# A change to a kernel

A Trainium2 kernel in Tile. Each change is traced through the code before it is run; then its result is given, and at the end why.

## The inputs

From the reference program:

~~~python
D_MODEL = 1024
BATCH = 1
SEQ = 512
DEPTH = 1
RET_HEADS = 8
RET_DK = 128
RET_DV = 256
RET_CHUNK = 128
ROPE_BASE = 10000.0
CONV_CH = D_MODEL
CONV_WIDTH = 31
D_FF = 2816
LN_EPS = 1e-5
QK_W = RET_HEADS * RET_DK
V_W = RET_HEADS * RET_DV
SPLIT_POINTS = tuple(int(p) for p in np.cumsum([QK_W, QK_W, V_W, V_W, CONV_CH, CONV_CH, D_MODEL]))
IN_W = 2 * QK_W + 2 * V_W + 2 * CONV_CH + 2 * D_MODEL
kernel_name = "hybrid_retention_conformer_macaron_deepnorm"
_first_inputs = setup_inputs
_narrow_inputs = setup_inputs
~~~

The reference program's inputs, by name, type and shape:

~~~text
x: float32 [1, 512, 1024]
ffn1_w_gate: float32 [1, 1024, 2816]
ffn1_w_up: float32 [1, 1024, 2816]
ffn1_w_down: float32 [1, 2816, 1024]
ln1_g: float32 [1, 1024]
ln1_b: float32 [1, 1024]
w_in: float32 [1, 1024, 10240]
b_in: float32 [1, 10240]
ret_gn_g: float32 [1, 2048]
conv_k: float32 [1, 31, 1, 1024]
conv_b: float32 [1, 1024]
conv_ln_g: float32 [1, 1024]
conv_ln_b: float32 [1, 1024]
w_ret_o: float32 [1, 2048, 1024]
w_conv_o: float32 [1, 1024, 1024]
w_out: float32 [1, 1024, 1024]
ln2_g: float32 [1, 1024]
ln2_b: float32 [1, 1024]
ffn2_w_gate: float32 [1, 1024, 2816]
ffn2_w_up: float32 [1, 1024, 2816]
ffn2_w_down: float32 [1, 2816, 1024]
ln3_g: float32 [1, 1024]
ln3_b: float32 [1, 1024]
~~~

## The kernel

This version passes the check below.

~~~python
from contextlib import ExitStack
import concourse.bass as bass
import concourse.tile as tile
from concourse import mybir
from concourse.masks import make_identity
from concourse._compat import with_exitstack
F32 = mybir.dt.float32
F32R = mybir.dt.float32r
AF = mybir.ActivationFunctionType
ALU = mybir.AluOpType
PSUM = bass.MemoryType.PSUM
DRAM = bass.MemoryType.DRAM
P = 128
S = 512
D = 1024
FF = 2816
H = 8
KD = D // P
ST = S // P
NF = FF // P
TAPS = 31
PAD = TAPS - 1
EPS = 1e-5
ALPHA = 2.0 ** 0.25
KR = 4
C_BIN = 0
C_CK = C_BIN + 80
C_CB = C_CK + 8 * TAPS
C_CG = C_CB + 8
C_CLB = C_CG + 8
C_GN = C_CLB + 8
NV = C_GN + 16
T_Q, T_K, T_V, T_G, T_A, T_B, T_R, T_C = 0, 8, 16, 32, 48, 56, 64, 72
@with_exitstack
def block_kernel(ctx, tc, ap, out):
    nc = tc.nc
    const = ctx.enter_context(tc.tile_pool(name="const", bufs=1))
    wpool = ctx.enter_context(tc.tile_pool(name="wpool", bufs=4))
    xpool = ctx.enter_context(tc.tile_pool(name="xpool", bufs=1))
    psum = ctx.enter_context(tc.tile_pool(name="psum", bufs=4, space=PSUM))
    dram = ctx.enter_context(tc.tile_pool(name="dram", bufs=1, space=DRAM))
    def pair():
        return psum.tile([P, 1024], F32, name="ps", tag="ps")
    def split(hi, lo, src):
        nc.scalar.copy(hi, src)
        nc.vector.tensor_tensor(lo, src, hi.bitcast(F32), op=ALU.subtract)
    def load_unit(src):
        raw = wpool.tile([P, 2048], F32, name="raw", tag="raw", bufs=2)
        nc.sync.dma_start(raw, src)
        parts = []
        for i in range(2):
            hi = wpool.tile([P, 1024], F32R, name="whi", tag="whi")
            lo = wpool.tile([P, 1024], F32R, name="wlo", tag="wlo")
            split(hi, lo, raw[:, i * 1024:(i + 1) * 1024])
            parts.append((hi, lo))
        return parts
    def mm3(ps, w, x, wsl, xsl, first, last):
        (wh, wl), (xh, xl) = w, x
        nc.tensor.matmul(ps, wh[wsl], xh[xsl], start=first, stop=False)
        nc.tensor.matmul(ps, wh[wsl], xl[xsl], start=False, stop=False)
        nc.tensor.matmul(ps, wl[wsl], xh[xsl], start=False, stop=last)
    xh = xpool.tile([P, KD, S], F32R, name="xh")
    xl = xpool.tile([P, KD, S], F32R, name="xl")
    vec = const.tile([P, NV], F32, name="vec")
    ident = const.tile([P, P], F32, name="ident")
    make_identity(nc, ident)
    mhalf = const.tile([P, ST], F32, name="mhalf")
    nc.gpsimd.memset(mhalf, -0.5)
    scratch1 = dram.tile([ST, P, D], F32, name="scratch1")
    scratch2 = dram.tile([ST, P, D], F32, name="scratch2")
    def vcol(i):
        return vec[:, i:i + 1]
    def feat_proj(ps, w, col):
        for k in range(KD):
            sl = (slice(None), slice(col + k * P, col + (k + 1) * P))
            mm3(ps, w, (xh, xl), sl, (slice(None), k, slice(None)), k == 0, k == KD - 1)
    def layer_norm(lnp, acc, res, res_scale, eps, row, dst, transposed):
        gb = lnp.tile([P, D], F32, name="ln_g", tag="ln_g")
        bb = lnp.tile([P, D], F32, name="ln_b", tag="ln_b")
        nc.sync.dma_start(gb, ap["ln"][row:row + 1, :].partition_broadcast(P))
        nc.sync.dma_start(bb, ap["ln"][row + 1:row + 2, :].partition_broadcast(P))
        for st in range(ST):
            r = lnp.tile([P, D], F32, name="ln_r", tag="ln_r", bufs=2)
            nc.sync.dma_start(r, res[st])
            y = lnp.tile([P, D], F32, name="ln_y", tag="ln_y", bufs=2)
            tot = lnp.tile([P, 1], F32, name="ln_s", tag="ln_s", bufs=4)
            nc.vector.scalar_tensor_tensor(y, r, res_scale, acc[st], op0=ALU.mult, op1=ALU.add, accum_out=tot)
            nmu = lnp.tile([P, 1], F32, name="ln_m", tag="ln_m", bufs=4)
            nc.vector.tensor_scalar_mul(nmu, tot, -1.0 / D)
            ssq = lnp.tile([P, 1], F32, name="ln_q", tag="ln_q", bufs=4)
            nc.scalar.activation(r, y, AF.Square, bias=nmu, accum_out=ssq)
            var = lnp.tile([P, 1], F32, name="ln_v", tag="ln_v", bufs=4)
            nc.vector.tensor_scalar(var, ssq, 1.0 / D, eps, op0=ALU.mult, op1=ALU.add)
            rstd = lnp.tile([P, 1], F32, name="ln_i", tag="ln_i", bufs=4)
            nc.gpsimd.tensor_tensor(rstd, var, mhalf[:, 0:1], op=ALU.pow)
            nc.vector.scalar_tensor_tensor(y, y, nmu, gb, op0=ALU.add, op1=ALU.mult)
            nc.vector.scalar_tensor_tensor(y, y, rstd, bb, op0=ALU.mult, op1=ALU.add)
            nc.sync.dma_start(dst[st], y)
            if transposed:
                tp = pair()
                for k in range(KD):
                    nc.tensor.transpose(tp[:, k * P:(k + 1) * P], y[:, k * P:(k + 1) * P], ident)
                tp3 = tp.rearrange("p (k s) -> p k s", s=P)
                sl = slice(st * P, (st + 1) * P)
                split(xh[:, :, sl], xl[:, :, sl], tp3)
    def token_proj(nk, parts_of, w_of):
        acc = [pair() for _ in range(ST)]
        def step(k, st, a, w):
            (ah, al), (wh, wl) = a, w
            sl = slice(st * P, (st + 1) * P)
            for x, ws in ((ah, (wh, wl)), (al, (wh,))):
                for wi, wx in enumerate(ws):
                    for hf in range(2):
                        nc.tensor.matmul(
                            acc[st][:, hf * 512:(hf + 1) * 512], x[:, sl], wx[:, hf * 512:(hf + 1) * 512],
                            start=(k == 0 and x is ah and wi == 0),
                            stop=(k == nk - 1 and x is al),
                        )
        for k in range(nk - KR):
            a, w = parts_of(k), w_of(k)
            for st in range(ST):
                step(k, st, a, w)
        tail = [(k, parts_of(k), w_of(k)) for k in range(nk - KR, nk)]
        for st in range(ST):
            for k, a, w in tail:
                step(k, st, a, w)
        return acc
    def unit_rows(dr):
        cache = {}
        def get(k):
            if k // 2 not in cache:
                cache[k // 2] = load_unit(dr[k // 2])
            return cache[k // 2][k % 2]
        return get
    def ffn(w_gu, w_dn, res, row, dst, transposed):
        with tc.tile_pool(name="ffn", bufs=2) as fp:
            h = [fp.tile([P, S], F32, name=f"h{ft}", tag="h", bufs=NF) for ft in range(NF)]
            for ft in range(NF):
                g_w, u_w = load_unit(w_gu[ft])
                ps = pair()
                feat_proj(ps[:, :S], g_w, 0)
                feat_proj(ps[:, S:], u_w, 0)
                sg = fp.tile([P, S], F32, name="sg")
                nc.scalar.activation(sg, ps[:, :S], AF.Silu)
                nc.vector.tensor_tensor(h[ft], ps[:, S:], sg, op=ALU.mult)
            def parts_of(k):
                hh = fp.tile([P, S], F32R, name="hh", bufs=KR + 1)
                hl = fp.tile([P, S], F32R, name="hl", bufs=KR + 1)
                split(hh, hl, h[k])
                return hh, hl
            acc = token_proj(NF, parts_of, unit_rows(w_dn))
            layer_norm(fp, acc, res, 2.0 * ALPHA, 4.0 * EPS, row, dst, transposed)
    with tc.tile_pool(name="xin", bufs=KD) as xp:
        for k in range(KD):
            xr = xp.tile([P, S], F32, name="xr")
            nc.sync.dma_start(xr, ap["xT"][:, k, :])
            split(xh[:, k, :], xl[:, k, :], xr)
    nc.sync.dma_start(vec, ap["vec"])
    ffn(ap["w1gu"], ap["w1dn"], ap["x"], 0, scratch1, True)
    w_in = ap["w_in"]
    with ExitStack() as mix:
        mp = mix.enter_context(tc.tile_pool(name="mix", bufs=1))
        cv = mp.tile([P, KD, S], F32, name="cv")
        def tok():
            return mp.tile([P, S], F32, name="z", tag="z", bufs=16)
        z = []
        with ExitStack() as hd:
            hp_ = hd.enter_context(tc.tile_pool(name="heads", bufs=1))
            cs = hp_.tile([P, 2, S], F32, name="cs")
            nc.sync.dma_start(cs, ap["cs"])
            conv_todo = []
            def conv_gen(i, up):
                c = cv[:, i, :]
                nc.vector.tensor_scalar(c, up[:, 0:S], vcol(C_CK + i * TAPS), vcol(C_CB + i), op0=ALU.mult, op1=ALU.add)
                for t in range(1, TAPS):
                    yield
                    nc.vector.scalar_tensor_tensor(c, up[:, t:t + S], vcol(C_CK + i * TAPS + t), c, op0=ALU.mult, op1=ALU.add)
            def conv_some(n):
                while n > 0 and conv_todo:
                    try:
                        next(conv_todo[0])
                    except StopIteration:
                        conv_todo.pop(0)
                    n -= 1
            for i in range(KD):
                b_w, a_w = load_unit(w_in[i])
                ps = pair()
                feat_proj(ps[:, :S], b_w, 0)
                feat_proj(ps[:, S:], a_w, 0)
                sgb = hp_.tile([P, S], F32, name="sgb", tag="t1", bufs=2)
                nc.scalar.activation(sgb, ps[:, :S], AF.Sigmoid, bias=vcol(C_BIN + T_B + i))
                up = hp_.tile([P, PAD + S], F32, name="up", bufs=3)
                nc.gpsimd.memset(up[:, :PAD], 0.0)
                nc.vector.scalar_tensor_tensor(up[:, PAD:], ps[:, S:], vcol(C_BIN + T_A + i), sgb, op0=ALU.add, op1=ALU.mult)
                conv_todo.append(conv_gen(i, up))
                conv_some(10)
            for hp in range(H // 2):
                base = 8 + 6 * hp
                qk = []
                for which, t0 in enumerate((T_Q, T_K)):
                    ws = load_unit(w_in[base + which])
                    ps = pair()
                    for j in range(2):
                        feat_proj(ps[:, j * S:(j + 1) * S], ws[j], 0)
                    for j in range(2):
                        pj = ps[:, j * S:(j + 1) * S]
                        bcol = C_BIN + t0 + 2 * hp + j
                        rc = hp_.tile([P, S], F32, name="rc", tag="t1", bufs=2)
                        rs = hp_.tile([P, S], F32, name="rs", tag="t2", bufs=2)
                        nc.scalar.activation(rs[0:64], pj[64:128], AF.Identity, bias=vec[64:128, bcol:bcol + 1])
                        nc.scalar.activation(rs[64:128], pj[0:64], AF.Identity, bias=vec[0:64, bcol:bcol + 1])
                        nc.vector.scalar_tensor_tensor(rc, pj, vcol(bcol), cs[:, 0, :], op0=ALU.add, op1=ALU.mult)
                        nc.vector.tensor_tensor(rs, rs, cs[:, 1, :], op=ALU.mult)
                        nc.vector.tensor_tensor(rc, rc, rs, op=ALU.add)
                        rh = hp_.tile([P, S], F32R, name="rh", tag="rh", bufs=4)
                        rl = hp_.tile([P, S], F32R, name="rl", tag="rl", bufs=4)
                        split(rh, rl, rc)
                        qk.append((rh, rl))
                    conv_some(10)
                bv = hp_.tile([P, 512], F32, name="bv", bufs=1)
                nc.sync.dma_start(bv, ap["b_v"][hp:hp + 1, :].partition_broadcast(P))
                vps = [pair(), pair()]
                for kk in range(2):
                    ws = load_unit(w_in[base + 2 + kk])
                    for k4 in range(4):
                        k = kk * 4 + k4
                        wh, wl = ws[k4 // 2]
                        csl = slice((k4 % 2) * 512, (k4 % 2) * 512 + 512)
                        for st in range(ST):
                            o = vps[st // 2][:, (st % 2) * 512:(st % 2) * 512 + 512]
                            ssl = slice(st * P, (st + 1) * P)
                            nc.tensor.matmul(o, xh[:, k, ssl], wh[:, csl], start=(k == 0), stop=False)
                            nc.tensor.matmul(o, xh[:, k, ssl], wl[:, csl], start=False, stop=False)
                            nc.tensor.matmul(o, xl[:, k, ssl], wh[:, csl], start=False, stop=(k == KD - 1))
                    conv_some(10)
                v = []
                for st in range(ST):
                    o = vps[st // 2][:, (st % 2) * 512:(st % 2) * 512 + 512]
                    vf = hp_.tile([P, 512], F32, name="vf", tag="t1", bufs=2)
                    nc.vector.tensor_tensor(vf, o, bv, op=ALU.add)
                    vh = hp_.tile([P, 512], F32R, name="vh", tag="vh", bufs=4)
                    vl = hp_.tile([P, 512], F32R, name="vl", tag="vl", bufs=4)
                    split(vh, vl, vf)
                    v.append((vh, vl))
                sg = []
                for kk in range(2):
                    ws = load_unit(w_in[base + 4 + kk])
                    ps = pair()
                    for j in range(2):
                        feat_proj(ps[:, j * S:(j + 1) * S], ws[j], 0)
                    for j in range(2):
                        g = hp_.tile([P, S], F32, name="g", tag="g", bufs=4)
                        nc.scalar.activation(g, ps[:, j * S:(j + 1) * S], AF.Silu, bias=vcol(C_BIN + T_G + 4 * hp + 2 * kk + j))
                        sg.append(g)
                    conv_some(10)
                for j in range(2):
                    hh = 2 * hp + j
                    q, k_ = qk[j], qk[2 + j]
                    mask = hp_.tile([P, S], F32, name="mask", bufs=1)
                    nc.sync.dma_start(mask, ap["mask"][hh])
                    ph = hp_.tile([P, 1280], F32R, name="ph")
                    pl = hp_.tile([P, 1280], F32R, name="pl")
                    off, offs = 0, []
                    for jj in range(2):
                        ps = pair()
                        for jb in (2 * jj, 2 * jj + 1):
                            n = S - jb * P
                            o = ps[:, (jb % 2) * 512:(jb % 2) * 512 + n]
                            mm3(o, k_, q, (slice(None), slice(jb * P, (jb + 1) * P)), (slice(None), slice(jb * P, S)), True, True)
                            pf = hp_.tile([P, S], F32, name="pf", tag="t2", bufs=2)
                            nc.vector.tensor_tensor(pf[:, :n], o, mask[:, :n], op=ALU.mult)
                            split(ph[:, off:off + n], pl[:, off:off + n], pf[:, :n])
                            offs.append(off)
                            off += n
                    rp = pair()
                    stats = hp_.tile([P, ST, 6], F32, name="gst", bufs=2)
                    mv = hp_.tile([P, ST, 2], F32, name="gmv", bufs=2)
                    for ib in range(ST):
                        o = rp[:, ib * 256:(ib + 1) * 256]
                        for jb in range(ib + 1):
                            psl = (slice(None), slice(offs[jb] + (ib - jb) * P, offs[jb] + (ib - jb + 1) * P))
                            mm3(o, (ph, pl), v[jb], psl, (slice(None), slice(j * 256, (j + 1) * 256)), jb == 0, jb == ib)
                        nc.vector.bn_stats(stats[:, ib, :], o)
                        nc.vector.bn_aggr(mv[:, ib, :], stats[:, ib, :])
                    rstd = hp_.tile([P, ST], F32, name="grs", bufs=2)
                    nmr = hp_.tile([P, ST], F32, name="gnm", bufs=2)
                    nc.vector.tensor_scalar_add(rstd, mv[:, :, 1], EPS)
                    nc.gpsimd.tensor_tensor(rstd, rstd, mhalf, op=ALU.pow)
                    nc.vector.scalar_tensor_tensor(nmr, mv[:, :, 0], -1.0, rstd, op0=ALU.mult, op1=ALU.mult)
                    rn = hp_.tile([P, ST, 256], F32, name="rn", bufs=1)
                    for ib in range(ST):
                        nc.scalar.activation(rn[:, ib, :], rp[:, ib * 256:(ib + 1) * 256], AF.Identity,
                                             bias=nmr[:, ib:ib + 1], scale=rstd[:, ib:ib + 1])
                    tp = pair()
                    for e in range(2):
                        for ib in range(ST):
                            nc.tensor.transpose(tp[:, e * 512 + ib * P:e * 512 + (ib + 1) * P], rn[:, ib, e * P:(e + 1) * P], ident)
                    for e in range(2):
                        i = 2 * hh + e
                        z.append(tok())
                        nc.vector.scalar_tensor_tensor(z[i], tp[:, e * 512:(e + 1) * 512], vcol(C_GN + i), sg[2 * j + e], op0=ALU.mult, op1=ALU.mult)
                    conv_some(10)
            conv_some(10 ** 6)
        lp = mix.enter_context(tc.tile_pool(name="late", bufs=1))
        acc = [pair() for _ in range(4)]
        w_of = unit_rows(ap["w_ret"])
        for k in range(16):
            zh = lp.tile([P, S], F32R, name="zh", bufs=2)
            zl = lp.tile([P, S], F32R, name="zl", bufs=2)
            split(zh, zl, z[k])
            w = w_of(k)
            for dt in range(KD):
                mm3(acc[dt // 2][:, (dt % 2) * 512:(dt % 2) * 512 + 512], w, (zh, zl),
                    (slice(None), slice(dt * P, (dt + 1) * P)), (slice(None), slice(None)), k == 0, k == 15)
        rt = [tok() for _ in range(KD)]
        for i in range(KD):
            nc.scalar.copy(rt[i], acc[i // 2][:, (i % 2) * S:(i % 2) * S + S])
        stats = lp.tile([P, ST, 2, 6], F32, name="cst")
        mv = lp.tile([P, ST, 2], F32, name="cmv")
        for st in range(ST):
            tp = pair()
            for i in range(KD):
                nc.tensor.transpose(tp[:, i * P:(i + 1) * P], cv[:, i, st * P:(st + 1) * P], ident)
            for hf in range(2):
                nc.vector.bn_stats(stats[:, st, hf, :], tp[:, hf * 512:(hf + 1) * 512])
            nc.vector.bn_aggr(mv[:, st, :], stats[:, st, :, :])
        rstd = lp.tile([P, ST], F32, name="crs")
        nc.vector.tensor_scalar_add(rstd, mv[:, :, 1], EPS)
        nc.gpsimd.tensor_tensor(rstd, rstd, mhalf, op=ALU.pow)
        bc = lp.tile([P, 2, ST, P], F32, name="cbc", tag="ln_y", bufs=2)
        nc.vector.tensor_copy(bc[:, 0], mv[:, :, 0:1].to_broadcast([P, ST, P]))
        nc.vector.tensor_copy(bc[:, 1], rstd.unsqueeze(2).to_broadcast([P, ST, P]))
        mr = pair()
        for a in range(2):
            for st in range(ST):
                nc.tensor.transpose(mr[:, a * 512 + st * P:a * 512 + (st + 1) * P], bc[:, a, st, :], ident)
        ch = lp.tile([P, KD, S], F32R, name="ch")
        cl = lp.tile([P, KD, S], F32R, name="cl")
        for i in range(KD):
            c = cv[:, i, :]
            nc.vector.tensor_tensor(c, c, mr[:, :512], op=ALU.subtract)
            nc.vector.tensor_tensor(c, c, mr[:, 512:], op=ALU.mult)
            nc.scalar.activation(c, c, AF.Silu, bias=vcol(C_CLB + i), scale=vcol(C_CG + i))
            split(ch[:, i, :], cl[:, i, :], c)
        sc = [tok() for _ in range(KD)]
        for i in range(KD):
            ws = load_unit(w_in[32 + i])
            ps = pair()
            feat_proj(ps[:, :S], ws[0], 0)
            feat_proj(ps[:, S:], ws[1], 0)
            sr = lp.tile([P, S], F32, name="sr", bufs=2)
            nc.scalar.activation(sr, ps[:, :S], AF.Sigmoid, bias=vcol(C_BIN + T_R + i))
            nc.scalar.activation(sc[i], ps[:, S:], AF.Sigmoid, bias=vcol(C_BIN + T_C + i))
            nc.vector.tensor_tensor(rt[i], rt[i], sr, op=ALU.mult)
        m = []
        for u in range(4):
            ws = load_unit(ap["w_conv"][u])
            ps = pair()
            for j in range(2):
                i = 2 * u + j
                o = ps[:, j * S:(j + 1) * S]
                for k in range(KD):
                    mm3(o, ws[j], (ch, cl), (slice(None), slice(k * P, (k + 1) * P)), (slice(None), k, slice(None)), k == 0, k == KD - 1)
                mf = lp.tile([P, S], F32, name="mf", tag="sr", bufs=2)
                nc.vector.tensor_tensor(mf, o, sc[i], op=ALU.mult)
                nc.vector.tensor_tensor(mf, mf, rt[i], op=ALU.add)
                m.append((xh[:, i, :], xl[:, i, :]))
                split(*m[i], mf)
        acc = token_proj(KD, lambda k: m[k], unit_rows(ap["w_out"]))
        layer_norm(lp, acc, scratch1, ALPHA, EPS, 2, scratch2, True)
    ffn(ap["w2gu"], ap["w2dn"], scratch2, 4, out, False)
_OUT_SHAPE = (1, S, D)
def _constants(np):
    f = np.float32
    half = P // 2
    freqs = (f(10000.0) ** (-(np.arange(half, dtype=f) / f(half)))).astype(f)
    ang = (np.arange(S, dtype=f)[:, None] * freqs[None, :]).astype(f)
    cos = np.cos(ang.astype(np.float64)).astype(f).T
    sin = np.sin(ang.astype(np.float64)).astype(f).T
    cs = np.stack([np.concatenate([cos, cos]), np.concatenate([-sin, sin])], axis=1)
    log_g = np.log(f(1.0) - np.exp2(f(-5.0) - np.arange(H, dtype=f)).astype(f)).astype(np.float64)
    diff = np.arange(S)[None, :] - np.arange(P)[:, None]
    mask = np.where(diff[None] >= 0, np.exp(np.maximum(diff, 0)[None] * log_g[:, None, None]), 0.0) * P ** -0.5
    return np.ascontiguousarray(cs, f), np.ascontiguousarray(mask, f)
def _layout(np, i):
    def feat(w, n):
        kt = w.shape[0] // P
        return w.reshape(kt, P, n, P).transpose(2, 1, 0, 3).reshape(n, P, kt * P)
    def rows(w):
        return w.reshape(-1, 2, P, D).transpose(0, 2, 1, 3).reshape(-1, P, 2 * D)
    def two(a, b):
        return np.concatenate([a, b], axis=2)
    o = {}
    x = i["x"][0]
    o["x"] = x.reshape(ST, P, D)
    o["xT"] = x.T.reshape(KD, P, S).transpose(1, 0, 2)
    for n in ("1", "2"):
        o[f"w{n}gu"] = two(feat(i[f"ffn{n}_w_gate"][0], NF), feat(i[f"ffn{n}_w_up"][0], NF))
        o[f"w{n}dn"] = rows(i[f"ffn{n}_w_down"][0])
    w = i["w_in"][0]
    t = feat(w, 80)
    units = [two(t[T_B:T_B + 8], t[T_A:T_A + 8])]
    wv = w[:, T_V * P:T_G * P].reshape(2, 4, P, 4, 512)
    for hp in range(H // 2):
        for t0 in (T_Q + 2 * hp, T_K + 2 * hp):
            units.append(two(t[t0:t0 + 1], t[t0 + 1:t0 + 2]))
        units.append(wv[:, :, :, hp, :].transpose(0, 2, 1, 3).reshape(2, P, 2048))
        for t0 in (T_G + 4 * hp, T_G + 4 * hp + 2):
            units.append(two(t[t0:t0 + 1], t[t0 + 1:t0 + 2]))
    units.append(two(t[T_R:T_R + 8], t[T_C:T_C + 8]))
    o["w_in"] = np.concatenate(units)
    o["w_ret"] = rows(i["w_ret_o"][0])
    c = feat(i["w_conv_o"][0], 8)
    o["w_conv"] = two(c[0::2], c[1::2])
    o["w_out"] = rows(i["w_out"][0])
    b = i["b_in"][0]
    o["b_v"] = b[T_V * P:T_G * P].reshape(4, 512)
    ck = i["conv_k"][0][:, 0, :].T.reshape(8, P, TAPS).transpose(1, 0, 2).reshape(P, 8 * TAPS)
    o["vec"] = np.concatenate(
        [b.reshape(80, P).T, ck]
        + [i[n][0].reshape(-1, P).T for n in ("conv_b", "conv_ln_g", "conv_ln_b", "ret_gn_g")], axis=1)
    o["ln"] = np.stack([i[f"ln{n}_{c}"][0] for n in (1, 2, 3) for c in "gb"])
    return o
def kernel(**inputs):
    import numpy as np
    import concourse.bacc as bacc
    from concourse.bass_utils import run_bass_kernel_spmd
    arrays = _layout(np, {k: np.asarray(v) for k, v in inputs.items()})
    arrays["cs"], arrays["mask"] = _constants(np)
    nc = bacc.Bacc("TRN2", target_bir_lowering=False, num_devices=1)
    feeds, aps = {}, {}
    for name, a in arrays.items():
        a = np.ascontiguousarray(a)
        feeds[f"in_{name}_dram"] = a
        aps[name] = nc.dram_tensor(f"in_{name}_dram", a.shape, mybir.dt.from_np(a.dtype), kind="ExternalInput").ap()
    out = nc.dram_tensor("out_dram", (ST, P, D), F32, kind="ExternalOutput").ap()
    with tile.TileContext(nc) as tc:
        block_kernel(tc, aps, out)
    r = run_bass_kernel_spmd(nc, [feeds], core_ids=[0])
    return r.results[0]["out_dram"].reshape(_OUT_SHAPE)
~~~

## The check

Each version is built for the chip and then run in the instruction-level simulator with its race detector on. The run must end, and the outputs must be finite and agree with the reference within bounds. A version can fail by a data race, a semaphore race, a deadlock, NaN or inf, wrong values, a read of memory that it has not written, or a refusal by the build. The simulator fills memory that was never written with NaN and refuses most reads of bytes that still belong to an earlier tile. Tile gives a tile its slot at its first write; tiles of one tag take their slots in the order in which the code first writes them, while other ready work may be reordered; a deadlock over slots is found when the kernel is built.

## Change 1, to the kernel above

~~~diff
--- before.py
+++ after.py
@@ -23,6 +23,10 @@
 EPS = 1e-5
 ALPHA = 2.0 ** 0.25
 KR = 4
+CONV_N = 6
+WHOLE = (slice(0, S),)
+AFTER_LN = (slice(0, 2 * P), slice(2 * P, 3 * P), slice(3 * P, S))
+U_QK, U_V, U_G, U_L, U_R = 0, 8, 16, 24, 32
 C_BIN = 0
 C_CK = C_BIN + 80
 C_CB = C_CK + 8 * TAPS
@@ -70,10 +74,10 @@
     scratch2 = dram.tile([ST, P, D], F32, name="scratch2")
     def vcol(i):
         return vec[:, i:i + 1]
-    def feat_proj(ps, w, col):
+    def feat_proj(ps, w, c=slice(0, S)):
         for k in range(KD):
-            sl = (slice(None), slice(col + k * P, col + (k + 1) * P))
-            mm3(ps, w, (xh, xl), sl, (slice(None), k, slice(None)), k == 0, k == KD - 1)
+            sl = (slice(None), slice(k * P, (k + 1) * P))
+            mm3(ps[:, c], w, (xh, xl), sl, (slice(None), k, c), k == 0, k == KD - 1)
     def layer_norm(lnp, acc, res, res_scale, eps, row, dst, transposed):
         gb = lnp.tile([P, D], F32, name="ln_g", tag="ln_g")
         bb = lnp.tile([P, D], F32, name="ln_b", tag="ln_b")
@@ -132,14 +136,15 @@
                 cache[k // 2] = load_unit(dr[k // 2])
             return cache[k // 2][k % 2]
         return get
-    def ffn(w_gu, w_dn, res, row, dst, transposed):
+    def ffn(w_gu, w_dn, res, row, dst, transposed, first):
         with tc.tile_pool(name="ffn", bufs=2) as fp:
             h = [fp.tile([P, S], F32, name=f"h{ft}", tag="h", bufs=NF) for ft in range(NF)]
             for ft in range(NF):
                 g_w, u_w = load_unit(w_gu[ft])
                 ps = pair()
-                feat_proj(ps[:, :S], g_w, 0)
-                feat_proj(ps[:, S:], u_w, 0)
+                for c in first if ft == 0 else WHOLE:
+                    feat_proj(ps[:, :S], g_w, c)
+                    feat_proj(ps[:, S:], u_w, c)
                 sg = fp.tile([P, S], F32, name="sg")
                 nc.scalar.activation(sg, ps[:, :S], AF.Silu)
                 nc.vector.tensor_tensor(h[ft], ps[:, S:], sg, op=ALU.mult)
@@ -156,83 +161,90 @@
             nc.sync.dma_start(xr, ap["xT"][:, k, :])
             split(xh[:, k, :], xl[:, k, :], xr)
     nc.sync.dma_start(vec, ap["vec"])
-    ffn(ap["w1gu"], ap["w1dn"], ap["x"], 0, scratch1, True)
+    ffn(ap["w1gu"], ap["w1dn"], ap["x"], 0, scratch1, True, WHOLE)
     w_in = ap["w_in"]
     with ExitStack() as mix:
         mp = mix.enter_context(tc.tile_pool(name="mix", bufs=1))
-        cv = mp.tile([P, KD, S], F32, name="cv")
-        def tok():
-            return mp.tile([P, S], F32, name="z", tag="z", bufs=16)
+        def tok(dtype=F32):
+            return mp.tile([P, S], dtype, name="z", tag="z", bufs=17)
+        def chan(dtype=F32):
+            return mp.tile([P, S], dtype, name="cv", tag="cv", bufs=KD + 1)
+        cv = [chan() for _ in range(KD)]
+        conv_todo = []
+        def conv_gen(i, up):
+            c = cv[i]
+            nc.vector.tensor_scalar(c, up[:, 0:S], vcol(C_CK + i * TAPS), vcol(C_CB + i), op0=ALU.mult, op1=ALU.add)
+            for t in range(1, TAPS):
+                yield
+                nc.vector.scalar_tensor_tensor(c, up[:, t:t + S], vcol(C_CK + i * TAPS + t), c, op0=ALU.mult, op1=ALU.add)
+        def conv_some(n):
+            while n > 0 and conv_todo:
+                try:
+                    next(conv_todo[0])
+                except StopIteration:
+                    conv_todo.pop(0)
+                n -= 1
+        def gate_unit(i, pool, sc):
+            ws = load_unit(w_in[U_R + i])
+            ps = pair()
+            feat_proj(ps[:, :S], ws[0])
+            feat_proj(ps[:, S:], ws[1])
+            sr = pool.tile([P, S], F32, name="sr", tag="sr", bufs=2)
+            nc.scalar.activation(sr, ps[:, :S], AF.Sigmoid, bias=vcol(C_BIN + T_R + i))
+            nc.scalar.activation(sc, ps[:, S:], AF.Sigmoid, bias=vcol(C_BIN + T_C + i))
+            return sr
         z = []
-        with ExitStack() as hd:
-            hp_ = hd.enter_context(tc.tile_pool(name="heads", bufs=1))
+        with tc.tile_pool(name="heads", bufs=1) as hp_:
             cs = hp_.tile([P, 2, S], F32, name="cs")
             nc.sync.dma_start(cs, ap["cs"])
-            conv_todo = []
-            def conv_gen(i, up):
-                c = cv[:, i, :]
-                nc.vector.tensor_scalar(c, up[:, 0:S], vcol(C_CK + i * TAPS), vcol(C_CB + i), op0=ALU.mult, op1=ALU.add)
-                for t in range(1, TAPS):
-                    yield
-                    nc.vector.scalar_tensor_tensor(c, up[:, t:t + S], vcol(C_CK + i * TAPS + t), c, op0=ALU.mult, op1=ALU.add)
-            def conv_some(n):
-                while n > 0 and conv_todo:
-                    try:
-                        next(conv_todo[0])
-                    except StopIteration:
-                        conv_todo.pop(0)
-                    n -= 1
-            for i in range(KD):
-                b_w, a_w = load_unit(w_in[i])
+            def glu(i):
+                ws = load_unit(w_in[U_L + i])
                 ps = pair()
-                feat_proj(ps[:, :S], b_w, 0)
-                feat_proj(ps[:, S:], a_w, 0)
+                feat_proj(ps[:, :S], ws[0])
+                feat_proj(ps[:, S:], ws[1])
                 sgb = hp_.tile([P, S], F32, name="sgb", tag="t1", bufs=2)
                 nc.scalar.activation(sgb, ps[:, :S], AF.Sigmoid, bias=vcol(C_BIN + T_B + i))
-                up = hp_.tile([P, PAD + S], F32, name="up", bufs=3)
+                up = mp.tile([P, PAD + S], F32, name="up", bufs=3)
                 nc.gpsimd.memset(up[:, :PAD], 0.0)
                 nc.vector.scalar_tensor_tensor(up[:, PAD:], ps[:, S:], vcol(C_BIN + T_A + i), sgb, op0=ALU.add, op1=ALU.mult)
                 conv_todo.append(conv_gen(i, up))
-                conv_some(10)
-            for hp in range(H // 2):
-                base = 8 + 6 * hp
-                qk = []
-                for which, t0 in enumerate((T_Q, T_K)):
-                    ws = load_unit(w_in[base + which])
-                    ps = pair()
-                    for j in range(2):
-                        feat_proj(ps[:, j * S:(j + 1) * S], ws[j], 0)
-                    for j in range(2):
-                        pj = ps[:, j * S:(j + 1) * S]
-                        bcol = C_BIN + t0 + 2 * hp + j
-                        rc = hp_.tile([P, S], F32, name="rc", tag="t1", bufs=2)
-                        rs = hp_.tile([P, S], F32, name="rs", tag="t2", bufs=2)
-                        nc.scalar.activation(rs[0:64], pj[64:128], AF.Identity, bias=vec[64:128, bcol:bcol + 1])
-                        nc.scalar.activation(rs[64:128], pj[0:64], AF.Identity, bias=vec[0:64, bcol:bcol + 1])
-                        nc.vector.scalar_tensor_tensor(rc, pj, vcol(bcol), cs[:, 0, :], op0=ALU.add, op1=ALU.mult)
-                        nc.vector.tensor_tensor(rs, rs, cs[:, 1, :], op=ALU.mult)
-                        nc.vector.tensor_tensor(rc, rc, rs, op=ALU.add)
-                        rh = hp_.tile([P, S], F32R, name="rh", tag="rh", bufs=4)
-                        rl = hp_.tile([P, S], F32R, name="rl", tag="rl", bufs=4)
-                        split(rh, rl, rc)
-                        qk.append((rh, rl))
-                    conv_some(10)
-                bv = hp_.tile([P, 512], F32, name="bv", bufs=1)
+            def qk_proj(h, cols=WHOLE):
+                ws = load_unit(w_in[U_QK + h])
+                ps = pair()
+                for c in cols:
+                    feat_proj(ps[:, :S], ws[0], c)
+                    feat_proj(ps[:, S:], ws[1], c)
+                r = []
+                for j, t0 in enumerate((T_Q, T_K)):
+                    pj = ps[:, j * S:(j + 1) * S]
+                    bcol = C_BIN + t0 + h
+                    rc = hp_.tile([P, S], F32, name="rc", tag="t1", bufs=2)
+                    rs = hp_.tile([P, S], F32, name="rs", tag="t2", bufs=2)
+                    nc.scalar.activation(rs[0:64], pj[64:128], AF.Identity, bias=vec[64:128, bcol:bcol + 1])
+                    nc.scalar.activation(rs[64:128], pj[0:64], AF.Identity, bias=vec[0:64, bcol:bcol + 1])
+                    nc.vector.scalar_tensor_tensor(rc, pj, vcol(bcol), cs[:, 0, :], op0=ALU.add, op1=ALU.mult)
+                    nc.vector.tensor_tensor(rs, rs, cs[:, 1, :], op=ALU.mult)
+                    nc.vector.tensor_tensor(rc, rc, rs, op=ALU.add)
+                    rh = hp_.tile([P, S], F32R, name="rh", tag="rh", bufs=2)
+                    rl = hp_.tile([P, S], F32R, name="rl", tag="rl", bufs=2)
+                    split(rh, rl, rc)
+                    r.append((rh, rl))
+                return r
+            def v_half(hp, kk, vps):
+                ws = load_unit(w_in[U_V + 2 * hp + kk])
+                for k4 in range(4):
+                    k = kk * 4 + k4
+                    wh, wl = ws[k4 // 2]
+                    csl = slice((k4 % 2) * 512, (k4 % 2) * 512 + 512)
+                    for st in range(ST):
+                        o = vps[st // 2][:, (st % 2) * 512:(st % 2) * 512 + 512]
+                        ssl = slice(st * P, (st + 1) * P)
+                        nc.tensor.matmul(o, xh[:, k, ssl], wh[:, csl], start=(k == 0), stop=False)
+                        nc.tensor.matmul(o, xh[:, k, ssl], wl[:, csl], start=False, stop=False)
+                        nc.tensor.matmul(o, xl[:, k, ssl], wh[:, csl], start=False, stop=(k == KD - 1))
+            def v_out(hp, vps):
+                bv = hp_.tile([P, 512], F32, name="bv")
                 nc.sync.dma_start(bv, ap["b_v"][hp:hp + 1, :].partition_broadcast(P))
-                vps = [pair(), pair()]
-                for kk in range(2):
-                    ws = load_unit(w_in[base + 2 + kk])
-                    for k4 in range(4):
-                        k = kk * 4 + k4
-                        wh, wl = ws[k4 // 2]
-                        csl = slice((k4 % 2) * 512, (k4 % 2) * 512 + 512)
-                        for st in range(ST):
-                            o = vps[st // 2][:, (st % 2) * 512:(st % 2) * 512 + 512]
-                            ssl = slice(st * P, (st + 1) * P)
-                            nc.tensor.matmul(o, xh[:, k, ssl], wh[:, csl], start=(k == 0), stop=False)
-                            nc.tensor.matmul(o, xh[:, k, ssl], wl[:, csl], start=False, stop=False)
-                            nc.tensor.matmul(o, xl[:, k, ssl], wh[:, csl], start=False, stop=(k == KD - 1))
-                    conv_some(10)
                 v = []
                 for st in range(ST):
                     o = vps[st // 2][:, (st % 2) * 512:(st % 2) * 512 + 512]
@@ -242,85 +254,132 @@
                     vl = hp_.tile([P, 512], F32R, name="vl", tag="vl", bufs=4)
                     split(vh, vl, vf)
                     v.append((vh, vl))
-                sg = []
-                for kk in range(2):
-                    ws = load_unit(w_in[base + 4 + kk])
+                return v
+            def g_unit(h):
+                ws = load_unit(w_in[U_G + h])
+                ps = pair()
+                gs = []
+                for j in range(2):
+                    feat_proj(ps[:, j * S:(j + 1) * S], ws[j])
+                for j in range(2):
+                    g = hp_.tile([P, S], F32, name="g", tag="g", bufs=2)
+                    nc.scalar.activation(g, ps[:, j * S:(j + 1) * S], AF.Silu, bias=vcol(C_BIN + T_G + 2 * h + j))
+                    gs.append(g)
+                return gs
+            def scores(h, qk):
+                q, k_ = qk
+                mask = hp_.tile([P, S], F32, name="mask")
+                nc.sync.dma_start(mask, ap["mask"][h])
+                ph = hp_.tile([P, 1280], F32R, name="ph")
+                pl = hp_.tile([P, 1280], F32R, name="pl")
+                off, offs = 0, []
+                for jj in range(2):
                     ps = pair()
-                    for j in range(2):
-                        feat_proj(ps[:, j * S:(j + 1) * S], ws[j], 0)
-                    for j in range(2):
-                        g = hp_.tile([P, S], F32, name="g", tag="g", bufs=4)
-                        nc.scalar.activation(g, ps[:, j * S:(j + 1) * S], AF.Silu, bias=vcol(C_BIN + T_G + 4 * hp + 2 * kk + j))
-                        sg.append(g)
-                    conv_some(10)
-                for j in range(2):
-                    hh = 2 * hp + j
-                    q, k_ = qk[j], qk[2 + j]
-                    mask = hp_.tile([P, S], F32, name="mask", bufs=1)
-                    nc.sync.dma_start(mask, ap["mask"][hh])
-                    ph = hp_.tile([P, 1280], F32R, name="ph")
-                    pl = hp_.tile([P, 1280], F32R, name="pl")
-                    off, offs = 0, []
-                    for jj in range(2):
-                        ps = pair()
-                        for jb in (2 * jj, 2 * jj + 1):
-                            n = S - jb * P
-                            o = ps[:, (jb % 2) * 512:(jb % 2) * 512 + n]
-                            mm3(o, k_, q, (slice(None), slice(jb * P, (jb + 1) * P)), (slice(None), slice(jb * P, S)), True, True)
-                            pf = hp_.tile([P, S], F32, name="pf", tag="t2", bufs=2)
-                            nc.vector.tensor_tensor(pf[:, :n], o, mask[:, :n], op=ALU.mult)
-                            split(ph[:, off:off + n], pl[:, off:off + n], pf[:, :n])
-                            offs.append(off)
-                            off += n
-                    rp = pair()
-                    stats = hp_.tile([P, ST, 6], F32, name="gst", bufs=2)
-                    mv = hp_.tile([P, ST, 2], F32, name="gmv", bufs=2)
+                    for jb in (2 * jj, 2 * jj + 1):
+                        n = S - jb * P
+                        o = ps[:, (jb % 2) * 512:(jb % 2) * 512 + n]
+                        mm3(o, k_, q, (slice(None), slice(jb * P, (jb + 1) * P)), (slice(None), slice(jb * P, S)), True, True)
+                        pf = hp_.tile([P, S], F32, name="pf", tag="t2", bufs=2)
+                        nc.vector.tensor_tensor(pf[:, :n], o, mask[:, :n], op=ALU.mult)
+                        split(ph[:, off:off + n], pl[:, off:off + n], pf[:, :n])
+                        offs.append(off)
+                        off += n
+                return ph, pl, offs
+            def retain(h, p, v):
+                ph, pl, offs = p
+                j = h % 2
+                rp = pair()
+                stats = hp_.tile([P, ST, 6], F32, name="gst", bufs=2)
+                mv = hp_.tile([P, ST, 2], F32, name="gmv", bufs=2)
+                for ib in range(ST):
+                    o = rp[:, ib * 256:(ib + 1) * 256]
+                    for jb in range(ib + 1):
+                        psl = (slice(None), slice(offs[jb] + (ib - jb) * P, offs[jb] + (ib - jb + 1) * P))
+                        mm3(o, (ph, pl), v[jb], psl, (slice(None), slice(j * 256, (j + 1) * 256)), jb == 0, jb == ib)
+                    nc.vector.bn_stats(stats[:, ib, :], o)
+                    nc.vector.bn_aggr(mv[:, ib, :], stats[:, ib, :])
+                rstd = hp_.tile([P, ST], F32, name="grs", bufs=2)
+                nmr = hp_.tile([P, ST], F32, name="gnm", bufs=2)
+                nc.vector.tensor_scalar_add(rstd, mv[:, :, 1], EPS)
+                nc.gpsimd.tensor_tensor(rstd, rstd, mhalf, op=ALU.pow)
+                nc.vector.scalar_tensor_tensor(nmr, mv[:, :, 0], -1.0, rstd, op0=ALU.mult, op1=ALU.mult)
+                rn = hp_.tile([P, ST, 256], F32, name="rn")
+                for ib in range(ST):
+                    nc.scalar.activation(rn[:, ib, :], rp[:, ib * 256:(ib + 1) * 256], AF.Identity,
+                                         bias=nmr[:, ib:ib + 1], scale=rstd[:, ib:ib + 1])
+                return rn
+            def gated(h, rn, gs):
+                tp = pair()
+                for e in range(2):
                     for ib in range(ST):
-                        o = rp[:, ib * 256:(ib + 1) * 256]
-                        for jb in range(ib + 1):
-                            psl = (slice(None), slice(offs[jb] + (ib - jb) * P, offs[jb] + (ib - jb + 1) * P))
-                            mm3(o, (ph, pl), v[jb], psl, (slice(None), slice(j * 256, (j + 1) * 256)), jb == 0, jb == ib)
-                        nc.vector.bn_stats(stats[:, ib, :], o)
-                        nc.vector.bn_aggr(mv[:, ib, :], stats[:, ib, :])
-                    rstd = hp_.tile([P, ST], F32, name="grs", bufs=2)
-                    nmr = hp_.tile([P, ST], F32, name="gnm", bufs=2)
-                    nc.vector.tensor_scalar_add(rstd, mv[:, :, 1], EPS)
-                    nc.gpsimd.tensor_tensor(rstd, rstd, mhalf, op=ALU.pow)
-                    nc.vector.scalar_tensor_tensor(nmr, mv[:, :, 0], -1.0, rstd, op0=ALU.mult, op1=ALU.mult)
-                    rn = hp_.tile([P, ST, 256], F32, name="rn", bufs=1)
-                    for ib in range(ST):
-                        nc.scalar.activation(rn[:, ib, :], rp[:, ib * 256:(ib + 1) * 256], AF.Identity,
-                                             bias=nmr[:, ib:ib + 1], scale=rstd[:, ib:ib + 1])
-                    tp = pair()
-                    for e in range(2):
-                        for ib in range(ST):
-                            nc.tensor.transpose(tp[:, e * 512 + ib * P:e * 512 + (ib + 1) * P], rn[:, ib, e * P:(e + 1) * P], ident)
-                    for e in range(2):
-                        i = 2 * hh + e
-                        z.append(tok())
-                        nc.vector.scalar_tensor_tensor(z[i], tp[:, e * 512:(e + 1) * 512], vcol(C_GN + i), sg[2 * j + e], op0=ALU.mult, op1=ALU.mult)
-                    conv_some(10)
-            conv_some(10 ** 6)
+                        nc.tensor.transpose(tp[:, e * 512 + ib * P:e * 512 + (ib + 1) * P], rn[:, ib, e * P:(e + 1) * P], ident)
+                for e in range(2):
+                    i = 2 * h + e
+                    z.append(tok())
+                    nc.vector.scalar_tensor_tensor(z[i], tp[:, e * 512:(e + 1) * 512], vcol(C_GN + i), gs[e], op0=ALU.mult, op1=ALU.mult)
+            glus = iter(range(KD))
+            qk = qk_proj(0, AFTER_LN)
+            glu(next(glus))
+            for hp in range(H // 2):
+                a, b = 2 * hp, 2 * hp + 1
+                vps = [pair(), pair()]
+                v_half(hp, 0, vps)
+                conv_some(CONV_N)
+                pa = scores(a, qk)
+                v_half(hp, 1, vps)
+                v = v_out(hp, vps)
+                conv_some(CONV_N)
+                qk = qk_proj(b)
+                conv_some(CONV_N)
+                ra = retain(a, pa, v)
+                ga = g_unit(a)
+                conv_some(CONV_N)
+                gated(a, ra, ga)
+                pb = scores(b, qk)
+                glu(next(glus))
+                conv_some(CONV_N)
+                rb = retain(b, pb, v)
+                gb = g_unit(b)
+                conv_some(CONV_N)
+                gated(b, rb, gb)
+                if hp < H // 2 - 1:
+                    qk = qk_proj(b + 1)
+                    conv_some(CONV_N)
+                    glu(next(glus))
+                    conv_some(CONV_N)
+        gp = mix.enter_context(tc.tile_pool(name="gates", bufs=1))
+        sc = [gp.tile([P, S], F32, name="sc0")]
+        rt = [gp.tile([P, S], F32, name=f"rt{i}") for i in range(KD)]
+        sr0 = gate_unit(0, gp, sc[0])
+        with tc.tile_pool(name="ret", bufs=1) as rp_:
+            zp = []
+            for k in range(16):
+                zh = rp_.tile([P, S], F32R, name=f"zh{k}")
+                zl = tok(F32R)
+                split(zh, zl, z[k])
+                zp.append((zh, zl))
+            for i in range(KD):
+                ws = load_unit(ap["w_ret"][i])
+                ps = pair()
+                for k in range(16):
+                    sl = (slice(None), slice((k % 8) * P, (k % 8 + 1) * P))
+                    mm3(ps[:, :S], ws[k // 8], zp[k], sl, (slice(None), slice(None)), k == 0, k == 15)
+                conv_some(CONV_N)
+                nc.scalar.copy(rt[i], ps[:, :S])
+        nc.vector.tensor_tensor(rt[0], rt[0], sr0, op=ALU.mult)
         lp = mix.enter_context(tc.tile_pool(name="late", bufs=1))
-        acc = [pair() for _ in range(4)]
-        w_of = unit_rows(ap["w_ret"])
-        for k in range(16):
-            zh = lp.tile([P, S], F32R, name="zh", bufs=2)
-            zl = lp.tile([P, S], F32R, name="zl", bufs=2)
-            split(zh, zl, z[k])
-            w = w_of(k)
-            for dt in range(KD):
-                mm3(acc[dt // 2][:, (dt % 2) * 512:(dt % 2) * 512 + 512], w, (zh, zl),
-                    (slice(None), slice(dt * P, (dt + 1) * P)), (slice(None), slice(None)), k == 0, k == 15)
-        rt = [tok() for _ in range(KD)]
-        for i in range(KD):
-            nc.scalar.copy(rt[i], acc[i // 2][:, (i % 2) * S:(i % 2) * S + S])
+        sc += [tok() for _ in range(1, KD)]
+        for i in range(1, 3):
+            sr = gate_unit(i, gp, sc[i])
+            nc.vector.tensor_tensor(rt[i], rt[i], sr, op=ALU.mult)
+            conv_some(2 * CONV_N)
+        conv_some(10 ** 6)
         stats = lp.tile([P, ST, 2, 6], F32, name="cst")
         mv = lp.tile([P, ST, 2], F32, name="cmv")
         for st in range(ST):
             tp = pair()
             for i in range(KD):
-                nc.tensor.transpose(tp[:, i * P:(i + 1) * P], cv[:, i, st * P:(st + 1) * P], ident)
+                nc.tensor.transpose(tp[:, i * P:(i + 1) * P], cv[i][:, st * P:(st + 1) * P], ident)
             for hf in range(2):
                 nc.vector.bn_stats(stats[:, st, hf, :], tp[:, hf * 512:(hf + 1) * 512])
             nc.vector.bn_aggr(mv[:, st, :], stats[:, st, :, :])
@@ -330,27 +389,25 @@
         bc = lp.tile([P, 2, ST, P], F32, name="cbc", tag="ln_y", bufs=2)
         nc.vector.tensor_copy(bc[:, 0], mv[:, :, 0:1].to_broadcast([P, ST, P]))
         nc.vector.tensor_copy(bc[:, 1], rstd.unsqueeze(2).to_broadcast([P, ST, P]))
+        sr = gate_unit(3, gp, sc[3])
+        nc.vector.tensor_tensor(rt[3], rt[3], sr, op=ALU.mult)
         mr = pair()
         for a in range(2):
             for st in range(ST):
                 nc.tensor.transpose(mr[:, a * 512 + st * P:a * 512 + (st + 1) * P], bc[:, a, st, :], ident)
+        cl = []
         ch = lp.tile([P, KD, S], F32R, name="ch")
-        cl = lp.tile([P, KD, S], F32R, name="cl")
-        for i in range(KD):
-            c = cv[:, i, :]
+        def conv_ln(i):
+            c = cv[i]
             nc.vector.tensor_tensor(c, c, mr[:, :512], op=ALU.subtract)
             nc.vector.tensor_tensor(c, c, mr[:, 512:], op=ALU.mult)
             nc.scalar.activation(c, c, AF.Silu, bias=vcol(C_CLB + i), scale=vcol(C_CG + i))
-            split(ch[:, i, :], cl[:, i, :], c)
-        sc = [tok() for _ in range(KD)]
-        for i in range(KD):
-            ws = load_unit(w_in[32 + i])
-            ps = pair()
-            feat_proj(ps[:, :S], ws[0], 0)
-            feat_proj(ps[:, S:], ws[1], 0)
-            sr = lp.tile([P, S], F32, name="sr", bufs=2)
-            nc.scalar.activation(sr, ps[:, :S], AF.Sigmoid, bias=vcol(C_BIN + T_R + i))
-            nc.scalar.activation(sc[i], ps[:, S:], AF.Sigmoid, bias=vcol(C_BIN + T_C + i))
+            cl.append(chan(F32R))
+            split(ch[:, i, :], cl[i], c)
+        for i in range(4, KD):
+            conv_ln(2 * i - 8)
+            conv_ln(2 * i - 7)
+            sr = gate_unit(i, gp, sc[i])
             nc.vector.tensor_tensor(rt[i], rt[i], sr, op=ALU.mult)
         m = []
         for u in range(4):
@@ -360,15 +417,16 @@
                 i = 2 * u + j
                 o = ps[:, j * S:(j + 1) * S]
                 for k in range(KD):
-                    mm3(o, ws[j], (ch, cl), (slice(None), slice(k * P, (k + 1) * P)), (slice(None), k, slice(None)), k == 0, k == KD - 1)
-                mf = lp.tile([P, S], F32, name="mf", tag="sr", bufs=2)
+                    sl = (slice(None), slice(k * P, (k + 1) * P))
+                    mm3(o, ws[j], (ch[:, k, :], cl[k]), sl, (slice(None), slice(None)), k == 0, k == KD - 1)
+                mf = gp.tile([P, S], F32, name="mf", tag="sr", bufs=2)
                 nc.vector.tensor_tensor(mf, o, sc[i], op=ALU.mult)
                 nc.vector.tensor_tensor(mf, mf, rt[i], op=ALU.add)
                 m.append((xh[:, i, :], xl[:, i, :]))
                 split(*m[i], mf)
         acc = token_proj(KD, lambda k: m[k], unit_rows(ap["w_out"]))
         layer_norm(lp, acc, scratch1, ALPHA, EPS, 2, scratch2, True)
-    ffn(ap["w2gu"], ap["w2dn"], scratch2, 4, out, False)
+    ffn(ap["w2gu"], ap["w2dn"], scratch2, 4, out, False, AFTER_LN)
 _OUT_SHAPE = (1, S, D)
 def _constants(np):
     f = np.float32
@@ -399,17 +457,16 @@
         o[f"w{n}dn"] = rows(i[f"ffn{n}_w_down"][0])
     w = i["w_in"][0]
     t = feat(w, 80)
-    units = [two(t[T_B:T_B + 8], t[T_A:T_A + 8])]
-    wv = w[:, T_V * P:T_G * P].reshape(2, 4, P, 4, 512)
-    for hp in range(H // 2):
-        for t0 in (T_Q + 2 * hp, T_K + 2 * hp):
-            units.append(two(t[t0:t0 + 1], t[t0 + 1:t0 + 2]))
-        units.append(wv[:, :, :, hp, :].transpose(0, 2, 1, 3).reshape(2, P, 2048))
-        for t0 in (T_G + 4 * hp, T_G + 4 * hp + 2):
-            units.append(two(t[t0:t0 + 1], t[t0 + 1:t0 + 2]))
-    units.append(two(t[T_R:T_R + 8], t[T_C:T_C + 8]))
+    wv = w[:, T_V * P:T_G * P].reshape(2, 4, P, 4, 512).transpose(3, 0, 2, 1, 4).reshape(8, P, 2048)
+    units = [
+        two(t[T_Q:T_Q + 8], t[T_K:T_K + 8]),
+        wv,
+        two(t[T_G:T_A:2], t[T_G + 1:T_A:2]),
+        two(t[T_B:T_B + 8], t[T_A:T_A + 8]),
+        two(t[T_R:T_R + 8], t[T_C:T_C + 8]),
+    ]
     o["w_in"] = np.concatenate(units)
-    o["w_ret"] = rows(i["w_ret_o"][0])
+    o["w_ret"] = feat(i["w_ret_o"][0], 8)
     c = feat(i["w_conv_o"][0], 8)
     o["w_conv"] = two(c[0::2], c[1::2])
     o["w_out"] = rows(i["w_out"][0])
~~~

### Trace

**1. Hunks in order.**
- Constants: `CONV_N`, column lists `WHOLE` and `AFTER_LN`, unit bases `U_QK, U_V, U_G, U_L, U_R` = 0, 8, 16, 24, 32.
- `feat_proj`: loses `col`, gains a column slice `c`, writes `ps[:, c]`.
- `ffn`: new `first`, used at `ft == 0`.
- `mix`: `z` gets 17 slots, `cv` becomes a tag with 9 slots, `up` moves to `mp`, `gate_unit` is factored out.
- `heads`: split into functions; `rh`, `rl`, `g` fall from 4 to 2 buffers; conv steps are paced by 6.
- `w_ret`: done per output tile, in new pools `gates` and `ret`; `zl` on tag `z`.
- Late part: `cl` on tag `cv`, gates interleaved with `conv_ln`, `mf` and `sr` in `gp`.
- `_layout`: new `w_in` order, `w_ret` through `feat`.

**2. Do the weight units match?** `two(t[T_Q:T_Q + 8], t[T_K:T_K + 8])` gives 8 units, so `w_in[U_QK + h]` holds Q and K of head h, with bias column `C_BIN + t0 + h`. `wv` has axes (kk, k4, P, hp, 512); `transpose(3, 0, 2, 1, 4)` gives (hp, kk, P, k4, 512), so unit 2·hp+kk has k4 at column k4·512, split by `ws[k4 // 2]` and `(k4 % 2) * 512`. `t[T_G:T_A:2]` with the odd partner gives tiles 32+2h and 33+2h; the bias `T_G + 2 * h + j` matches. The L units are B then A, and `glu` takes the sigmoid of the first half. R, C stand at 32..39. The total is 40 units. `feat(w_ret_o, 8)` is (8, P, 16·128): `ws[k // 8]` with `(k % 8) * P` picks contraction tile k for output i. All agree.

**3. Column slices in one bank.** `AFTER_LN` is 0:256, 256:384, 384:512, covering 512. For each c, the 24 matmuls into `ps[:, c]` run from `k == 0` to `k == KD - 1` before the next c starts in that bank. Does the second start destroy the first group? The Trainium skill's PSUM page says the starting matmul clears written bits over the bank, not data, and overwrites its own columns. Group 0:256 is finished by then, so its sums stand. In `v_half`, groups stay open across `scores`, but each `o` is a whole bank and `scores` uses other pair slots; `start=(k == 0)` occurs only in half 0.

**4. Conv pacing against `up`, 3 slots.** A generator takes 31 `next` calls: the first does `tensor_scalar`, the 31st does t=30 and ends. Counts emitted at each `glu`: glu0 at 0, glu1 at 24, glu2 at 42, glu3 at 72, glu4 at 90, glu5 at 120, glu6 at 138, glu7 at 168. `up` 3 needs conv 0 done (31 ≤ 72); `up` 4 needs 62 ≤ 90; `up` 5 needs 93 ≤ 120; `up` 6 needs 124 ≤ 138; `up` 7 needs 155 ≤ 168. No later reader blocks a slot. Number of glus: 1 + 4 + 3 = 8. The heads end at 180, the `w_ret` loop brings 228, two gates 252 against the 248 needed, and `conv_some(10 ** 6)` stands as backstop before the transposes. `up` lives in `mp`, so it outlives `heads`.

**5. Head tags with fewer slots.** `rh`/`rl`: `qk_proj(b)` follows `scores(a, qk)`, the last reader of head a; `qk_proj(b + 1)` follows `scores(b, qk)`. `ph`, one slot: `retain(a, pa, v)` precedes `scores(b, qk)`, and `retain(b, ...)` precedes the next trip. `g`: `gated(a, ra, ga)` precedes `g_unit(b)`. `rn`: `gated(a, ...)` precedes `retain(b, ...)`. `vh`: four tiles, last read in `retain(b)`, before the next `v_out`. The first trip, middle and last (no next `qk_proj`) behave alike.

**6. PSUM slots, 4 pairs.** In a trip `vps` holds two, `scores(a)` uses the other two, `v_out` frees `vps`. `retain` holds `rp` while `g_unit` takes another; then `tp`. In layer norm, `scalar_tensor_tensor` has read `acc[st]` before that trip's `tp` is written, so each `tp` can get a slot, and for its slot the following `ps` needs at most an earlier `tp` to be released. Later `mr` holds one until `conv_ln(7)`, leaving three. No cycle.

**7. Tag `z`, 17 slots.** Sixteen z tiles are written. `zl` 0 takes the seventeenth slot; `zl` 1 needs z0, whose last readers are the two instructions of `split(zh, zl, z[k])` at k=0. `zl` 15 needs only z14's end. `sc` 1..7 are first written after the whole `w_ret` loop, when z15 and every `zl` are finished. F32 and F32R are both 4 bytes.

**8. Tag `cv`, 9 slots.** Conv generators run first-in first-out, so first writes go c0..c7. `cl` 0 takes the ninth; `cl` 1 takes cv0's slot, last read by `split(ch[:, i, :], cl[i], c)` at i=0. Calls run 2i−8, 2i−7 for i = 4..7, giving 0..7, so `cl.append` indices match.

**9. `gates` and `ret` names.** `sc0`, `rt0..7`, `zh0..15` carry no tag in one-buffer pools. Would they share a slot? All 16 `zh` stay live, so sharing would deadlock. The names differ per tile, evidently to separate them; the documented default speaks of the variable name, and the builder's handling of an explicit `name` is not printed. This leaves a residual doubt, not a demonstrated fault. `sr0` holds one of two `sr` slots until `nc.vector.tensor_tensor(rt[0], rt[0], sr0, ...)`; no other `sr` comes between.

**10. Space, in bytes per partition.** Base: 2016 + 49152 + 32768 = 83936. `mix`: 34816 + 18432 + 3·2176 = 59776. `heads`: 59392 plus about 384 of small tiles, peak 203488. `gates` 2048 + 16384 + 4096 = 22528; `ret` 32768, peak 199008. `late`: 256 + 8192 (`ln_y`) + 16384 (`ch`) + 8192 (`ln_g`, `ln_b`) + 8192 (`ln_r`) + 640 = 41856, peak 208096. The SBUF page gives 224 KiB less 16 KiB, 212992, so 4896 remain. `ret` closes before `late` opens.

**11. Values and operands.** Every rt is written by `nc.scalar.copy(rt[i], ps[:, :S])` before its gate multiply; sc[i] is written by its `gate_unit` before `mf`. All gate units read `xh`/`xl` before `split(*m[i], mf)` rewrites them. `conv_ln` has one PSUM input per VectorE instruction; the PSUM page's limit of one holds. GpSimd touches only SBUF (`memset` of `up`, `pow`).

**12. Weighing.** No certain fault was met. The riskiest new access is `zl = tok(F32R)` over the z slots, closed by the in-order `split(zh, zl, z[k])`. Doubt remains in the default tag of step 9 and the 4896-byte margin. The forecast is a pass.

Verdict before the run: it passes the check (chance of passing: 87 in 100).

### Result

The version passed the check.

## Why change 1 passed

A near version was refused by the build:

~~~text
ValueError: Not enough space for pool "ret" with 64 kb per partition, max_allocated=0 in MemoryType.SB. There was 35.5 kb per partition left
  Pool allocated at kernel.py:352
  line 490, in kernel: block_kernel(tc, aps, out)
~~~

From that version to this one (the hunks that bear on the fault; 3 others are left out):

~~~diff
--- before.py
+++ after.py
@@ -166,10 +166,12 @@
     with ExitStack() as mix:
         mp = mix.enter_context(tc.tile_pool(name="mix", bufs=1))
-        cv = mp.tile([P, KD, S], F32, name="cv")
-        def tok():
-            return mp.tile([P, S], F32, name="z", tag="z", bufs=16)
+        def tok(dtype=F32):
+            return mp.tile([P, S], dtype, name="z", tag="z", bufs=17)
+        def chan(dtype=F32):
+            return mp.tile([P, S], dtype, name="cv", tag="cv", bufs=KD + 1)
+        cv = [chan() for _ in range(KD)]
         conv_todo = []
         def conv_gen(i, up):
-            c = cv[:, i, :]
+            c = cv[i]
             nc.vector.tensor_scalar(c, up[:, 0:S], vcol(C_CK + i * TAPS), vcol(C_CB + i), op0=ALU.mult, op1=ALU.add)
             for t in range(1, TAPS):
@@ -347,5 +349,5 @@
                     conv_some(CONV_N)
         gp = mix.enter_context(tc.tile_pool(name="gates", bufs=1))
-        sc = [gp.tile([P, S], F32, name=f"sc{i}") for i in range(KD)]
+        sc = [gp.tile([P, S], F32, name="sc0")]
         rt = [gp.tile([P, S], F32, name=f"rt{i}") for i in range(KD)]
         sr0 = gate_unit(0, gp, sc[0])
@@ -354,5 +356,5 @@
             for k in range(16):
                 zh = rp_.tile([P, S], F32R, name=f"zh{k}")
-                zl = rp_.tile([P, S], F32R, name="zl", tag="zl", bufs=16)
+                zl = tok(F32R)
                 split(zh, zl, z[k])
                 zp.append((zh, zl))
@@ -367,4 +369,5 @@
         nc.vector.tensor_tensor(rt[0], rt[0], sr0, op=ALU.mult)
         lp = mix.enter_context(tc.tile_pool(name="late", bufs=1))
+        sc += [tok() for _ in range(1, KD)]
         for i in range(1, 3):
             sr = gate_unit(i, gp, sc[i])
~~~

The near version's fault is SBUF space when `ret` opens: all 16 split pairs must live together, because every `ws[k // 8]` output tile reads `zp[k]` for k = 0..15.

In the near version `zl` had its own tag with `bufs=16`, so `ret` held 16 `zh` and 16 `zl` of 2 KiB: 64 KiB, the message's figure. `gates` then held eight `sc`, eight `rt` and two `sr`, 36 KiB. With 83936 bytes of base pools and 55680 in `mix`, 36512 of the page's 212992 bytes remain, about 35.7 KiB, near the 35.5 kb reported.

Now `zl = tok(F32R)` takes the spare seventeenth z slot, and each later `zl` takes the slot of the z tile just split, so `ret` needs 32 KiB. That alone would not do: the extra `z` and `cv` slots cost 4 KiB and would leave about 31.7 KiB. `sc = [gp.tile([P, S], F32, name="sc0")]` with `sc += [tok() for _ in range(1, KD)]` gives back 14 KiB, leaving about 46600 bytes.

The rule comes from the message: a pool must fit in the space left when it is allocated. The reuse is sound because `split(zh, zl, z[k])` is the last reader of `z[k]`.

On a chip. No chip run of this version is shown, and a pass in the simulator leaves that open.

The trace in hindsight. The forecast was right. Steps 7 and 10 decided it: slot reuse by `zl`, and a `ret` of 32768 bytes inside the limit of about 208 KiB.

Recounted: conv steps 24, 42, 72, 90, 120, 138, 168 at the glus; 180, 228 and 252 afterwards; peaks 203488, 199008 and 208096.

Step 9 rested partly on unprinted builder handling of `name`. The result settles it: the near version's 64 kb is 16 `zh` plus 16 `zl`, so differently named tiles do get separate slots. The pools of step 10 also fitted, though the message's 35.5 kb against the 35.7 KiB counted suggests that its 4896-byte margin is slightly too wide.

To carry over. When tiles move into another pool's tag to save space, total every pool open at each allocation, including the slots added to the lending tag, and check that each borrowed slot's earlier tile has its last reader before the instruction that first writes the next tile in that slot.
